# A change to a kernel

A Trainium2 kernel in Tile. Each change is traced through the code before it is run; then its result is given, and at the end why.

## The inputs

From the reference program:

~~~python
D_MODEL = 1024
BATCH = 1
SEQ = 1024
DEPTH = 1
N_HEADS = 8
HEAD_DIM = 64
ATT_WIDTH = N_HEADS * HEAD_DIM
PATTERNS = ((128, 1), (512, 4), (2048, 16))
SSM_GROUPS = 16
SSM_GROUP_CH = 16
SSM_WIDTH = SSM_GROUPS * SSM_GROUP_CH
SSM_STATE = 64
D_FF = 2048
CONV_W = 3
IN_WIDTH = 3 * ATT_WIDTH + SSM_WIDTH + 2 * D_MODEL
EPS = 1e-6
NEG_INF = -1e30
kernel_name = "gated_dilated_attn_s5_hybrid_block"
_drawn_inputs = setup_inputs
def setup_inputs(seed: int = 0) -> dict:
    key = jax.random.key(seed)
    ks = jax.random.split(key, 32)
    f32 = jnp.float32
    L, D, G, N, C = DEPTH, D_MODEL, SSM_GROUPS, SSM_STATE, SSM_GROUP_CH
    nrm = lambda k, shape, sc: jax.random.normal(k, shape, f32) * sc
    inp = {}
    inp["x"] = nrm(ks[0], (BATCH, SEQ, D), 1.0)
    inp["c"] = nrm(ks[1], (BATCH, D), 1.0)
    inp["w_ada"] = nrm(ks[2], (L, D, 6 * D), 0.5 * D ** -0.5)
    inp["b_ada"] = nrm(ks[3], (L, 6 * D), 0.02)
    inp["g_mix"] = 1.0 + nrm(ks[4], (L, D), 0.02)
    inp["w_in"] = nrm(ks[5], (L, D, IN_WIDTH), D ** -0.5)
    inp["b_gate"] = nrm(ks[6], (L, 2 * D), 0.02)
    inp["a_re"] = -0.5 + nrm(ks[7], (L, G, N), 0.01)
    inp["a_im"] = jnp.pi * jnp.arange(N, dtype=f32)[None, None, :] + nrm(ks[8], (L, G, N), 0.01)
    inp["log_dt"] = jax.random.uniform(ks[9], (L, G), f32, math.log(1e-3), math.log(1e-1))
    inp["b_re"] = nrm(ks[10], (L, G, N, C), (2 * C) ** -0.5)
    inp["b_im"] = nrm(ks[11], (L, G, N, C), (2 * C) ** -0.5)
    inp["c_re"] = nrm(ks[12], (L, G, C, N), (2 * N) ** -0.5)
    inp["c_im"] = nrm(ks[13], (L, G, C, N), (2 * N) ** -0.5)
    inp["d_skip"] = nrm(ks[14], (L, SSM_WIDTH), 1.0)
    inp["w_glu"] = nrm(ks[15], (L, SSM_WIDTH, SSM_WIDTH), SSM_WIDTH ** -0.5)
    inp["b_glu"] = nrm(ks[16], (L, SSM_WIDTH), 0.02)
    inp["w_proj_att"] = nrm(ks[17], (L, ATT_WIDTH, D), ATT_WIDTH ** -0.5)
    inp["w_proj_ssm"] = nrm(ks[18], (L, SSM_WIDTH, D), SSM_WIDTH ** -0.5)
    inp["w_out"] = nrm(ks[19], (L, D, D), D ** -0.5)
    inp["g_ffn"] = 1.0 + nrm(ks[20], (L, D), 0.02)
    inp["w_up"] = nrm(ks[21], (L, D, 2 * D_FF), D ** -0.5)
    inp["w_conv"] = nrm(ks[22], (L, CONV_W, D_FF), CONV_W ** -0.5)
    inp["b_conv"] = nrm(ks[23], (L, D_FF), 0.02)
    inp["w_down"] = nrm(ks[24], (L, D_FF, D), D_FF ** -0.5)
    inp["g_final"] = 1.0 + nrm(ks[25], (D,), 0.02)
    return inp
def setup_inputs(seed=0):
    import zlib
    import numpy as np
    out = dict(_drawn_inputs(seed))
    spreads = {}
    factors = {'b_ada': 3.139,
     'g_mix': 8.0,
     'b_gate': 8.0,
     'a_re': 64.0,
     'a_im': 64.0,
     'log_dt': 64.0,
     'b_re': 64.0,
     'b_im': 64.0,
     'c_re': 64.0,
     'c_im': 64.0,
     'b_glu': 30.879,
     'g_ffn': 8.0,
     'b_conv': 23.106,
     'g_final': 7.808}
    for name, (base, spread) in spreads.items():
        noise = np.random.default_rng([zlib.crc32(name.encode()), seed]).standard_normal(out[name].shape)
        drawn = base * np.exp(spread * noise) if base else spread * noise
        out[name] = __import__('jax').numpy.asarray(drawn.astype(out[name].dtype))
    for name, factor in factors.items():
        out[name] = (out[name] * factor).astype(out[name].dtype)
    return out
~~~

## The kernel

This version passes the check below. Parts that the changes do not touch are left out, as marked.

~~~python
import math
from contextlib import ExitStack
import numpy as np
import concourse.bass as bass
import concourse.tile as tile
from concourse import mybir
from concourse.masks import make_identity
F32 = mybir.dt.float32
R32 = mybir.dt.float32r
AF = mybir.ActivationFunctionType
OP = mybir.AluOpType
PSUM = bass.MemoryType.PSUM
P = 128
D = 1024
S = 1024
KT = D // P
HF = 512
NH = 8
HD = 64
G = 16
NS = 64
C = 16
ND = KT // 2
T = 8
J = S // T
# ... lines 26 to 36 left out
U2A, U2B = 7.5, 3.0
ADA1 = 8.0
FIN = 5.0
PREP = 4
ORD0 = ("a11", "s2", "a12", "s3", "s1", "s4", "a22")
AT0 = (-7, -7, -5, -5, -3, -3, 0)
MORE = (0, 1, 2)
QLOAD = ((-7, -7, -4, -3, -1, 1, 3), (-9, -8, -4, -2, 10, 0, 15))
QHI = ((-5, -3, 0, 2, 3, 5, 6), (-7, -5, -2, 0, 12, 2, 17))
# ... lines 46 to 52 stand in the diff
S5_LAG, S5_Y = 2.0, (3.0, 8.0)
LEVEL, LEVEL_COL, LO_LAG = 0.9, 0.007, 1.4
C_BADA, C_GMIX, C_GFFN, C_GFIN, C_BGATE, C_BGLU, C_BCONV, C_WCONV = 0, 48, 56, 64, 72, 88, 90, 106
NCOL = 154
TWO_PI = 2.0 * math.pi
PI_1 = 6.28125
PI_2 = float(np.float32(np.round((TWO_PI - PI_1) * 2 ** 20) / 2 ** 20))
PI_3 = TWO_PI - PI_1 - PI_2
MAGIC = 1.5 * 2.0 ** 23
PI_IN = 3.1415925
class Weights:
    def __init__(self, b, items):
        self.b, self.items = b, items
        self.raw, self.done, self.nl, self.ns = {}, {}, 0, 0
        self.slow, self.pending, self.held, self.second = False, None, {}, 0
        self.wide = self.limit = len(items)
    def _load_to(self, n):
        b = self.b
        while self.nl < min(n, self.limit):
            ap, cols = self.items[self.nl]
            second = self.nl % 2 == 1 and self.nl >= self.second
            if self.held.get(second, -1) >= self.ns:
# ... lines 75 to 79 left out
                t = b.raw.tile([P, 1024], F32, name="wraw", tag="wraw")
            b.nc.sync.dma_start(t[:, :cols], ap)
            self.raw[self.nl] = t
            self.nl += 1
    def _split_to(self, n):
        b, nc = self.b, self.b.nc
        while self.ns < min(n, len(self.items)):
            self.finish()
            self._load_to(self.ns + 1)
            cols = self.items[self.ns][1]
            raw = self.raw.pop(self.ns)
            if self.ns >= self.small and ((self.ns - self.small) % 3 == 0 or self.wide + 2 <= self.ns < self.wide + 4 or
                                          self.ns >= len(self.items) - 2):
                w = b.A([P, 2, 1024], R32, "whA")
            else:
                w = b.whl.tile([P, 2, 1024], R32, name="whl", tag="whl")
# ... lines 96 to 98 left out
            self.pending = self._parts(w, raw, cols, lo, 256 if self.slow else cols, self.ns)
            b.spawn(self.pending)
    def _parts(self, w, raw, cols, lo, step, n):
        nc = self.b.nc
        for c in range(0, cols, step):
            cs = slice(c, c + step)
            nc.scalar.activation(w[:, 0, cs], raw[:, cs], AF.Copy)
            if step == cols:
                yield LO_LAG
            lo.tensor_sub(w[:, 1, cs], raw[:, cs], w[:, 0, cs].bitcast(F32))
            if c + step == cols:
                self._load_to(n + 2)
            yield 0.8
    def finish(self):
        if self.pending is not None:
            self.b.drain(self.pending)
            for _ in self.pending:
                pass
            self.pending = None
    def get(self, i):
        self._split_to(i + 1)
        if self.ns == i + 1:
            self.finish()
        return self.done.pop(i)
    def prefetch(self, n):
        self._split_to(n)
class Builder:
    def __init__(self, tc, I, O):
        self.tc, self.nc, self.I, self.O = tc, tc.nc, I, O
        self.clock = 0.0
        self.bg = []
    def unit(self, us):
        self.clock += us
        for t in list(self.bg):
            while t in self.bg and t[1] <= self.clock:
                try:
                    t[1] = self.clock + next(t[0])
                except StopIteration:
                    self.bg.remove(t)
    def spawn(self, gen, delay=0.0):
        self.bg.append([gen, self.clock + delay])
    def drain(self, *gens):
        for t in list(self.bg):
            if not gens or t[0] in gens:
                for _ in t[0]:
                    pass
                self.bg.remove(t)
        if self.bg and not gens:
            self.drain()
    def ps(self, tag):
        return self.psum.tile([P, HF], F32, name="ps_" + tag, tag=tag, bufs={"mm": 2, "s": 2, "t": 2, "o": 2}[tag])
    def A(self, shape, dt, name="pgA"):
        return self.pgA.tile(shape, dt, name=name, tag="A")
    def B(self, shape, dt, name="pgB"):
        return self.pgB.tile(shape, dt, name=name, tag="B")
    def tp(self, dt=F32, shape=None):
        return self.tpp.tile(shape or [P, HF], dt, name="tp", tag="tp")
    def mm3(self, ps, wh, wl, xh, xl, first, last):
        nc = self.nc
        nc.tensor.matmul(ps, wh, xh, start=first, stop=False)
        nc.tensor.matmul(ps, wh, xl, start=False, stop=False)
        nc.tensor.matmul(ps, wl, xh, start=False, stop=last)
    def group(self, ps, w, kt, X, hf, c0=0):
# ... lines 162 to 166 left out
    def part(self, ps, w, x, cs):
        for k in range(KT // 2):
            xh, xl = x(k)
            ws = slice(k * P, (k + 1) * P)
            self.mm3(ps, w[:, 0, ws], w[:, 1, ws], xh[:, cs], xl[:, cs], k == 0, k == KT // 2 - 1)
            self.unit(0.65 * (cs.stop - cs.start) / HF)
    def run(self, gen):
        for us in gen:
            self.unit(us)
def body(tc, I, O, dbg=None):
    b = Builder(tc, I, O)
    nc = tc.nc
    with ExitStack() as ctx:
        ctx.enter_context(tc.manual_schedule())
        cst = ctx.enter_context(tc.tile_pool(name="cst", bufs=1))
        b.whl = ctx.enter_context(tc.tile_pool(name="whl", bufs=2))
        b.pgA = ctx.enter_context(tc.tile_pool(name="pgA", bufs=17))
        b.pgB = ctx.enter_context(tc.tile_pool(name="pgB", bufs=6))
        b.raw = ctx.enter_context(tc.tile_pool(name="raw", bufs=1))
        b.psum = ctx.enter_context(tc.tile_pool(name="psum", bufs=1, space=PSUM))
# ... lines 187 to 189 left out
        cols = cst.tile([P, NCOL], F32, name="cols")
        nc.sync.dma_start(cols, I["cols"])
        b.cols = cols
        pk = ExitStack()
        pkl = pk.enter_context(tc.tile_pool(name="pkl", bufs=1))
        KL = [pkl.tile([P, 2, S], R32, name=f"KL{i}") for i in range(2)]
# ... lines 196 to 199 left out
        pg1 = p1.enter_context(tc.tile_pool(name="pg1", bufs=1))
        b.tpp = p1.enter_context(tc.tile_pool(name="tp1", bufs=3))
        xs = [b.B([P, S], F32, "xk") if k < 6 else pg1.tile([P, S], F32, name=f"x{k}") for k in range(KT)]
        spar = cst.tile([P, 3, G], F32, name="spar")
        items = []
        for p in range(1, 4):
            items += [(I["wq"][p], 1024), (I["wk"][p], 1024)]
        items += [(I["wus"][1], 1024)]
        i_att = len(items) + 5
        att_order = "g0 g1 g2 p0 p1 p2 g3 p3 g4 p4 g5 p5 g6 p6 g7 p7".split()
        for it in att_order:
            m = int(it[1])
            items += [(I["wga"][m], 1024) if it[0] == "g" else (I["wpa"][m], 512)]
        i_mrg = len(items)
        merge_order = "g0 g1 g2 g3 glu g4 p0 g5 p2 g6 p4 g7 p6".split()
        for it in merge_order:
            items += [(I["wglu"], 512) if it == "glu" else (I["wgs"][int(it[1])], 1024) if it[0] == "g" else
                      (I["wps"][int(it[1]) // 2], 512)]
        i_out = len(items)
        items += [(I["wout"][m], 1024) for _ in range(2) for m in range(KT)]
        i_up = len(items)
        items += [(I["wup"][j], 1024) for j in (0, FT // 2, FT, FT + FT // 2)]
        W = Weights(b, items)
        W.wide, W.small, W.vec = i_up, i_out, i_mrg + 4
        W.second = i_att
        ident = cst.tile([P, P], F32, name="ident")
        make_identity(nc, ident)
        b.nones = cst.tile([P, P], F32, name="nones")
        nc.vector.memset(b.nones, -1.0)
        b.epsc = cst.tile([P, 1], F32, name="epsc")
        nc.vector.memset(b.epsc, EPS)
        mod = cst.tile([P, 48], F32, name="mod")
        gs1 = cst.tile([P, KT], F32, name="gs1")
        gs2 = cst.tile([P, KT], F32, name="gs2")
        mcol = cst.tile([P, 16, 4], F32, name="mcol")
# ... lines 235 to 237 left out
        for _ in range(WARM):
            nc.tensor.matmul(wps[:, :P], b.nones, b.nones, start=True, stop=True)
        halves = [slice(0, HF), slice(HF, S)]
        rr = pg1.tile([P, S], F32, name="rr")
        rows, raws = {}, {}
        def load_row(j):
            if j % 2 == 0:
                page = b.A([P, 2, D], F32, "ada")
                rows[j], rows[j + 1] = page[:, 0], page[:, 1]
            nc.sync.dma_start(rows[j], I["wada"][j * P:(j + 1) * P])
        def load_w(i):
            t = b.raw.tile([P, 1024], F32, name="wraw", tag="wraw") if i % 2 else \
                pg1.tile([P, 1024], F32, name="wvx", tag="wvx")
            src = I["w0"][i] if i < 4 else I["wv"][i - 4]
            for cs in halves if i == 0 else [slice(0, 1024)]:
                nc.sync.dma_start(t[:, cs], src[:, cs])
# ... lines 254 to 260 stand in the diff
        def split_hi(i):
            raw = raws.pop(i)
            w = b.whl.tile([P, 2, 1024], R32, name="whl", tag="whl") if i == 1 else b.A([P, 2, 1024], R32, "whA")
            nc.scalar.activation(w[:, 0], raw, AF.Copy)
            return w, lambda: nc.vector.tensor_sub(w[:, 1], raw, w[:, 0].bitcast(F32))
        def xg_hi(k, parts):
            if k not in xg:
                xg[k] = b.A([P, 2, S], R32, "xg")
            for hs in parts:
                nc.scalar.activation(xg[k][:, 0, hs], xs[k][:, hs], AF.Copy, scale=gs1[:, k:k + 1])
        def row_dot(j):
            row = rows.pop(j)
            ada_dot(nc, mod, j, row, csil)
        def load_x(k):
            load_row(KT + k)
            nc.sync.dma_start(xs[k], I["xT"][k])
            if k in (0, 1):
                load_w(k)
        for k in range(3):
# ... lines 280 to 298 stand in the diff
                w, low = split_hi(k // 2)
                w0.append(w)
            row_dot(KT + k)
            nc.vector.tensor_scalar(gs1[:, k:k + 1], mod[:, KT + k:KT + k + 1], base[:, k:k + 1],
                                    cols[:, C_GMIX + k:C_GMIX + k + 1], op0=OP.add, op1=OP.mult)
            xg_hi(k, [slice(0, S)])
            if low:
                low()
        def prep_b(k, parts=(slice(0, S),)):
            for hs in parts:
                nc.vector.scalar_tensor_tensor(xg[k][:, 1, hs], xs[k][:, hs], gs1[:, k:k + 1],
                                               xg[k][:, 0, hs].bitcast(F32), op0=OP.mult, op1=OP.subtract)
        def prep_first():
            row_dot(KT)
            nc.vector.tensor_scalar(gs1[:, 0:1], mod[:, KT:KT + 1], base[:, 0:1], cols[:, C_GMIX:C_GMIX + 1],
                                    op0=OP.add, op1=OP.mult)
            xg_hi(0, halves[:1])
            raw = raws.pop(0)
            w = b.whl.tile([P, 2, 1024], R32, name="whl", tag="whl")
            w0.append(w)
            for hs in halves:
                nc.scalar.activation(w[:, 0, hs], raw[:, hs], AF.Copy)
                if hs.start == 0:
                    xg_hi(0, halves[1:])
            low = lambda hs: nc.vector.tensor_sub(w[:, 1, hs], raw[:, hs], w[:, 0, hs].bitcast(F32))
            prep_b(0, halves[:1])
            low(halves[0])
            prep_b(0, halves[1:])
            return lambda: low(halves[1])
        def root(_):
            q, r = ssq[:, 0], ssq[:, 1]
            nc.scalar.activation(r, q, AF.Abs_reciprocal_sqrt, bias=b.epsc, scale=1.0 / D)
            t = b.tp()[:, :KT]
# ... lines 332 to 337 stand in the diff
            for i in range(4):
                nc.scalar.activation(diag[h2][:, i * P:(i + 1) * P], ident, AF.Copy, scale=ssq[:, 1, 4 * h2 + i:4 * h2 + i + 1])
        def spread_b(h2):
# ... lines 341 to 348 stand in the diff
        load_x(3)
        prep_a(1)
        rest()
        for k in range(KT):
            if k + 4 < KT:
# ... lines 354 to 375 stand in the diff
                w = w0[k // 2][:, :, o + t * P:o + (t + 1) * P]
# ... lines 377 to 435 stand in the diff
            nc.scalar.activation(x, x, AF.Identity, bias=bias0[:, t:t + 1])
            return x
        usd = [b.dram.tile([P, T, J], F32, name=f"usd{q}") for q in range(2)]
        ur = {}
        V = []
        def put_v(t):
            if not V:
# ... lines 443 to 452 stand in the diff
            QK[p] = (qs, kh, KL[p % 2])
        def put_q(p, hf, ps):
            qs, hs = QK[p][0], halves[hf]
            nc.scalar.activation(qs[0:64, 0, hs], ps[0:64], AF.Copy, scale=-0.125)
            nc.scalar.activation(qs[64:128, 1, hs], ps[64:128], AF.Copy, scale=-0.125)
            yield 0.7
            nc.vector.scalar_tensor_tensor(qs[64:128, 0, hs], ps[0:64], -0.125, qs[0:64, 0, hs].bitcast(F32),
                                           op0=OP.mult, op1=OP.subtract)
            yield 1.3
            nc.vector.scalar_tensor_tensor(qs[0:64, 1, hs], ps[64:128], -0.125, qs[64:128, 1, hs].bitcast(F32),
                                           op0=OP.mult, op1=OP.subtract)
        def put_k(p, hf, ps):
            (_, kh, kl), hs = QK[p], halves[hf]
            nc.scalar.activation(kh[0:64, 0, hs], ps[0:64], AF.Copy)
            nc.scalar.activation(kh[64:128, 1, hs], ps[64:128], AF.Copy)
# ... lines 468 to 470 left out
            nc.vector.tensor_sub(kl[64:128, 1, hs], ps[64:128], kh[64:128, 1, hs].bitcast(F32))
            yield 0.7
            nc.vector.tensor_copy(kh[64:128, 0, hs], kh[0:64, 0, hs].bitcast(F32))
            yield 0.7
            nc.vector.tensor_copy(kh[0:64, 1, hs], kh[64:128, 1, hs].bitcast(F32))
        def put_us(m, hf, ps):
            if hf == 0:
                ur[m] = b.B([P, T, J], F32, "usr")
            nc.scalar.activation(ur[m][:, :, hf * 64:(hf + 1) * 64], ps.rearrange("p (j t) -> p t j", t=T), AF.Copy)
# ... lines 480 to 516 stand in the diff
                        W.prefetch(k // 3)
                o = (k % 2) * 512
                for t in range(4 * hf, 4 * hf + 4):
# ... lines 520 to 528 stand in the diff
        pS = p2.enter_context(tc.tile_pool(name="pS", bufs=1))
        b.tpp = p2.enter_context(tc.tile_pool(name="tp2", bufs=2))
        near = b.B([P, 2, HF], F32, "near")
        far = pS.tile([P, HF], F32, name="far")
# ... lines 533 to 540 stand in the diff
        del us0, x
        def U(k, hf):
            return u[k][:, 0, hf * HF:(hf + 1) * HF], u[k][:, 1, hf * HF:(hf + 1) * HF]
        iw = 0
        def gen_qk(p):
            i = iw + 2 * (p - 1)
            qk_tiles(p)
            for j, put in enumerate((put_q, put_k)):
                w = W.get(i + j)
                W.prefetch(i + j + 2)
                for hf in range(2):
                    ps = b.ps("mm")
                    yield from b.group(ps, w, KT, U, hf)
                    b.spawn(put(p, hf, ps))
        def gen_us():
            i = iw + 6
            w = W.get(i)
# ... lines 558 to 561 left out
        Oat = []
# ... lines 563 to 569 left out
        def Oa(k, hf):
            return Oat[k][:, 0, hf * HF:(hf + 1) * HF], Oat[k][:, 1, hf * HF:(hf + 1) * HF]
        def gen_3a():
            for n, it in enumerate(att_order):
# ... lines 574 to 576 left out
                w = W.get(iw3 + n)
                W.prefetch(iw3 + n + 2)
                if it[0] == "g" and m % 2 == 0:
                    Tm.append(b.A([P, 2, S], F32, "Tm"))
                tm = Tm[m // 2][:, m % 2]
                for hf in range(2):
                    hs = slice(hf * HF, (hf + 1) * HF)
                    if it[0] == "g":
                        ps = b.ps("mm")
                        yield from b.group(ps, w, KT, U, hf)
                        nc.scalar.activation(tm[:, hs], ps, AF.Sigmoid, bias=cols[:, C_BGATE + m:C_BGATE + m + 1])
                    else:
                        ps = b.ps("s")
                        yield from b.group(ps, w, 4, Oa, hf)
# ... lines 591 to 597 stand in the diff
        pk.close()
        if dbg == "att":
            for p in range(4):
                for q in range(2):
                    nc.sync.dma_start(O["dbg"][p, q], Oat[p][:, q].bitcast(F32))
            return
        b.raw2 = ctx.enter_context(tc.tile_pool(name="raw2", bufs=1))
        p3 = ExitStack()
        pC = p3.enter_context(tc.tile_pool(name="pC", bufs=3))
# ... lines 607 to 613 left out
        coeff = s5_coefficients(nc, spar, pw, ff, AA, b.tp()[:, :8 * G].rearrange("p (i g) -> p i g", g=G))
        s5 = S5(b, I, pw, ff, AA, ident, usd, pC1, zs, cols)
        b.spawn(s5.chain(coeff))
        b.run(fill)
        Oat = None
        iw = iw3 + 2 * KT
        h = []
        def load_h(m):
            ht = b.B([P, S], F32, "h") if m < 6 else b.E([P, S], F32, "h")
            nc.sync.dma_start(ht, I["xT"][m])
            h.append(ht)
        merged, sgs = [], {}
        def gate_ssm(m, wg):
            if m % 2 == 0:
                page = b.A([P, 2, S], F32, "sg")
                sgs[m], sgs[m + 1] = page[:, 0], page[:, 1]
            sig = sgs[m]
            for hf in range(2):
                ps = b.ps("mm")
                b.run(b.group(ps, wg, KT, U, hf))
                nc.scalar.activation(sig[:, hf * HF:(hf + 1) * HF], ps, AF.Sigmoid,
                                     bias=cols[:, C_BGATE + KT + m:C_BGATE + KT + m + 1])
# ... lines 636 to 638 left out
        def proj_ssm(m0, wp, more):
            for e in range(2):
                merged.append(b.A([P, 2, S], R32, "merged"))
            for hf in range(2):
                hs = slice(hf * HF, (hf + 1) * HF)
                for e in range(2):
# ... lines 645 to 651 left out
                    nc.scalar.activation(mt[:, 0, hs], t, AF.Copy)
                    for fn in lows:
                        fn()
                    lows[:] = [lambda mt=mt, t=t, hs=hs: nc.vector.tensor_sub(mt[:, 1, hs], t, mt[:, 0, hs].bitcast(F32))]
                more()
            del sgs[m0], sgs[m0 + 1]
        def gen_ada():
            order = list(range(16, 24)) + list(range(32, 40))
            ld = []
            for n in range(len(order) + 2):
                if n < len(order):
                    ld.append(b.B([P, D], F32, "adaB"))
                    nc.scalar.dma_start(ld[n], I["wada"][order[n] * P:(order[n] + 1) * P])
                yield 1.6
                if n >= 2:
                    ada_dot(nc, mod, order[n - 2], ld[n - 2], csl)
                yield 1.6
        def add_bias(j0, j1):
            nc.vector.tensor_add(mod[:, j0:j1], mod[:, j0:j1], cols[:, C_BADA + j0:C_BADA + j1])
        def gen_ada2(j0, pace, ahead):
            page = b.A([P, 2, D], F32, "cpage")
            load_c(b, page[:, 0])
            ld = []
            def load():
                ld.append(b.A([P, 2, D], F32, "ada2"))
                wa = I["wada"]
# ... lines 678 to 691 left out
        for n, it in enumerate(merge_order):
            w = W.get(iw + n)
            if it == "glu":
                b.drain()
# ... lines 696 to 708 left out
            else:
                if n == len(merge_order) - 1:
                    b.drain()
# ... lines 712 to 715 left out
        b.drain()
        for fn in lows:
# ... lines 718 to 821 left out
        def gen_ada1(j0, pace):
            page = b.A([P, 2, D], F32, "ada1")
# ... lines 824 to 831 left out
        for hf in range(2):
# ... lines 833 to 841 left out
            if hf == 0:
                b.drain(ga2)
            b.spawn(gen_u2b() if hf else gen_u2a(), U2B if hf else U2A)
        edge = cst.tile([P, 2, 2], F32, name="edge")
        page = {}
# ... lines 847 to 924 left out
        def add(n, name):
            a11, a12, a21, a22 = [raws[n][e][:, q * HF:(q + 1) * HF] for e in range(2) for q in range(2)]
            v = nc.vector
            if n not in scr:
                scr[n] = b.whl.tile([P, 4, HF], F32, name="scr", tag="whl")
            if name == "s2":
                v.tensor_add(scr[n][:, 0], a21, a22)
                v.tensor_sub(scr[n][:, 1], scr[n][:, 0], a11)
            elif name == "s3":
                v.tensor_sub(scr[n][:, 2], a11, a21)
            elif name == "s4":
                v.tensor_sub(scr[n][:, 3], a12, scr[n][:, 1])
        def prep(n, name):
            if name[0] == "a":
                src = raws[n][int(name[1]) - 1][:, int(name[2]) * HF - HF:int(name[2]) * HF]
            else:
                src = scr[n][:, int(name[1]) - 1]
# ... lines 942 to 952 left out
        def at(p, fn, *a):
# ... lines 954 to 1012 left out
        ws = [W.get(i_up), W.get(i_up + 1)]
        page[0] = b.A([P, 2, S], F32, "f")
# ... lines 1015 to 1018 left out
        for hf in range(2):
# ... lines 1020 to 1047 left out
        hp = {}
# ... lines 1049 to 1080 left out
        def finish(n, e, hf, c, hs=None):
# ... lines 1082 to 1092 left out
            last = j == ND - 1 and (hf == 1 or e == 1)
# ... lines 1094 to 1103 left out
        def product(n, name, ps, first, cs=slice(0, HF), keep=False):
            a, o = prods[name]
            w, x = half[n, a] if keep else half.pop((n, a)), op(o)
            for k in range(KT // 2):
                xh, xl = x(k)
                ws = slice(k * P, (k + 1) * P)
# ... lines 1110 to 1135 left out
                bank[n, "A"] = b.ps("mm")
# ... lines 1137 to 1191 left out
        b.drain()
# ... lines 1193 to 1212 left out
def rms_of(b, acc, ends):
    ps = b.ps("o")[:, :acc.shape[-1]]
    b.nc.tensor.matmul(ps, b.nones, acc, start=True, stop=False)
    for n, x in enumerate(ends):
        b.nc.tensor.matmul(ps, b.nones, x, start=False, stop=n == len(ends) - 1)
    list(rsqrt_of(b, acc, ps))
def rsqrt_of(b, r, ps):
    nc = b.nc
    nc.scalar.activation(r, ps, AF.Abs_reciprocal_sqrt, bias=b.epsc, scale=-1.0 / D)
    t = b.tp()[:, :r.shape[-1]]
    nc.scalar.activation(t, r, AF.Square, scale=math.sqrt(0.5 / D))
    yield
    nc.vector.scalar_tensor_tensor(t, ps, -EPS * D, t, op0=OP.add, op1=OP.mult)
    nc.vector.scalar_tensor_tensor(r, t, 1.5, r, op0=OP.add, op1=OP.mult)
def mod_a(nc, hi, x, t, gs, r, sh):
    nc.vector.scalar_tensor_tensor(t, x, gs, r, op0=OP.mult, op1=OP.mult)
    nc.scalar.activation(hi, t, AF.Identity, bias=sh)
def mod_b(nc, hi, lo, t, sh):
    nc.vector.scalar_tensor_tensor(lo, t, sh, hi.bitcast(F32), op0=OP.add, op1=OP.subtract)
def load_c(b, t):
    c = b.I["c"]
    b.nc.sync.dma_start(t, bass.AP(tensor=c.tensor, offset=c.offset, ap=[[0, P], [1, D]]))
def silu_of(b, page):
    b.nc.scalar.activation(page[:, 1], page[:, 0], AF.Sigmoid)
    b.nc.vector.tensor_mul(page[:, 1], page[:, 1], page[:, 0])
    return page[:, 1]
def ada_dot(nc, mod, j, a, csil):
    nc.vector.tensor_tensor_reduce(out=a, in0=a, in1=csil, op0=OP.mult, op1=OP.add, scale=1.0, scalar=0.0,
                                   accum_out=mod[:, j:j + 1])
def cmul(nc, orr, oi, ar, ai, br, bi, t0, t1):
    v = nc.vector
    v.tensor_mul(t0, ar, br)
    v.tensor_mul(t1, ai, bi)
    v.tensor_sub(orr, t0, t1)
    v.tensor_mul(t0, ar, bi)
    v.tensor_mul(t1, ai, br)
    v.tensor_add(oi, t0, t1)
def s5_coefficients(nc, spar, pw, ff, AA, sc):
    v, a = nc.vector, nc.scalar
    lr, li, ld = spar[:, 0], spar[:, 1], spar[:, 2]
    dt, mag, ang, kk, rr, sn, cn, t0 = [sc[:, i] for i in range(8)]
    t1, den, nr, hh = dt, rr, kk, ang
    yield 1.5
    a.activation(dt, ld, AF.Exp)
    v.tensor_mul(t0, lr, dt)
    a.activation(mag, t0, AF.Exp)
    v.tensor_mul(ang, li, dt)
    v.tensor_scalar(kk, ang, 1.0 / TWO_PI, MAGIC, op0=OP.mult, op1=OP.add)
    v.tensor_scalar(kk, kk, -MAGIC, None, op0=OP.add)
    v.scalar_tensor_tensor(rr, kk, -PI_1, ang, op0=OP.mult, op1=OP.add)
    v.scalar_tensor_tensor(rr, kk, -PI_2, rr, op0=OP.mult, op1=OP.add)
    v.scalar_tensor_tensor(rr, kk, -PI_3, rr, op0=OP.mult, op1=OP.add)
    v.tensor_scalar(rr, rr, PI_IN, -PI_IN, op0=OP.min, op1=OP.max)
    a.activation(sn, rr, AF.Sin)
    a.activation(hh, rr, AF.Sin, scale=0.5)
    yield 1.5
    v.tensor_mul(t0, hh, hh)
    v.tensor_scalar(cn, t0, -2.0, 1.0, op0=OP.mult, op1=OP.add)
# ... lines 1271 to 1274 left out
    v.tensor_scalar(nr, pw[:, 0, 1], -1.0, None, op0=OP.add)
    ni = pw[:, 1, 1]
    v.tensor_mul(t0, lr, lr)
    v.tensor_mul(t1, li, li)
    v.tensor_add(den, t0, t1)
    v.reciprocal(den, den)
    v.tensor_mul(t0, nr, lr)
    v.tensor_mul(t1, ni, li)
    v.tensor_add(t0, t0, t1)
    v.tensor_mul(ff[:, 0], t0, den)
    v.tensor_mul(t0, ni, lr)
    v.tensor_mul(t1, nr, li)
    v.tensor_sub(t0, t0, t1)
    v.tensor_mul(ff[:, 1], t0, den)
    yield 1.5
    for n in (1, 2, 4):
        t0, t1 = sc[:, 0:n], sc[:, 4:4 + n]
        bc = [pw[:, i, n:n + 1].to_broadcast([P, n, G]) for i in range(2)]
        cmul(nc, pw[:, 0, n + 1:2 * n + 1], pw[:, 1, n + 1:2 * n + 1], pw[:, 0, 1:n + 1], pw[:, 1, 1:n + 1],
             bc[0], bc[1], t0, t1)
        yield 1.5
    v.tensor_copy(AA[:, :, 0], pw[:, :, 8])
    for l in range(6):
        cmul(nc, AA[:, 0, l + 1], AA[:, 1, l + 1], AA[:, 0, l], AA[:, 1, l], AA[:, 0, l], AA[:, 1, l],
# ... lines 1299 to 1305 stand in the diff
    def load_near(h):
        nc.sync.dma_start(near[:, h % 2], b.I["bt"][h, :, HF:])
    def chunks(i):
        return [(i + 1) * P] if i < 4 else [(i - 3) * P, HF]
    later = {}
    def score(step, job, e, c):
        p, h2, j = job
        i = 2 * j + e
        if e == 0 and c == 0:
            hd = 2 * p + h2
            if j == 0:
                if hd > 0:
                    nc.sync.dma_start(far, b.I["bt"][hd, :, :HF])
            if j == 1 and hd + 1 < NH:
                load_near(hd + 1)
            st[job] = pS.tile([P, (4 * j + 3) * P], F32, name=f"S{j}", tag=f"S{j}")
        qs, kh, kl = QK[p]
# ... lines 1323 to 1328 left out
        ps = b.ps("s")
        qsl = slice(i * P, (i + 1) * P)
        nc.tensor.matmul(ps[:, :ch[c]], qs[:, h2, qsl], kh[:, h2, k0:k1], start=True, stop=False)
        nc.tensor.matmul(ps[:, :ch[c]], qs[:, h2, qsl], kl[:, h2, k0:k1], start=False, stop=True)
        mc = mcol[:, (h2 * 4 + j) * 2 + e]
        nc.vector.tensor_tensor_reduce(out=tl[:, k0:k1], in0=ps[:, :ch[c]],
                                       in1=near[:, h2, (3 - i) * P + k0:(3 - i) * P + k1] if i < 4 else
                                       (near[:, h2, (3 - i) * P + k0:(3 - i) * P + k1] if c else
                                        far[:, (7 - i) * P + k0:(7 - i) * P + k1]),
                                       op0=OP.add, op1=OP.min, scale=1.0, scalar=3e38, accum_out=mc[:, c:c + 1])
        if c == len(ch) - 1:
            if c == 1:
                nc.vector.tensor_tensor(mc[:, 0:1], mc[:, 0:1], mc[:, 1:2], op=OP.min)
            def soft():
                nc.scalar.activation(tl, tl, AF.Exp, bias=mc[:, 0:1], scale=-1.0, accum_out=mc[:, 2:3])
            def norm():
                nc.vector.reciprocal(mc[:, 3:4], mc[:, 2:3])
                nc.gpsimd.tensor_scalar(tl, tl, mc[:, 3:4], 0.0, op0=OP.mult, op1=OP.add)
            later.setdefault(step + 1, []).append(soft)
            later.setdefault(step + 2, []).append(norm)
# ... lines 1349 to 1352 left out
    def transpose(step, g):
        job, jj = blist[g]
        p, h2, j = job
        sl = st[job]
        tps = b.ps("t")
        o1 = (2 * j + 1) * P
        last = jj == j
        src = [2 * jj * P, o1 + 2 * jj * P]
        src += [o1 + (2 * jj + 1) * P] if last else [(2 * jj + 1) * P, o1 + (2 * jj + 1) * P]
        for n, o in enumerate(src):
            nc.tensor.transpose(tps[:, n * P:(n + 1) * P], sl[:, o:o + P], ident)
        w = len(src) * P
        pt = b.B([P, 2, HF], R32, "PT")
        nc.scalar.activation(pt[:, 0, :w], tps[:, :w], AF.Copy)
        later.setdefault(step + 1, []).insert(
            0, lambda: nc.vector.tensor_sub(pt[:, 1, :w], tps[:, :w], pt[:, 0, :w].bitcast(F32)))
        PT[g] = pt
    def pv(g):
        job, jj = blist[g]
        p, h2, j = job
        pt = PT.pop(g)
# ... lines 1374 to 1376 left out
        last = jj == j
        for q in range(2):
            nc.tensor.matmul(o[:, 0:256], V[p][:, 2 * jj, h2], pt[:, q, 0:256], start=(jj == 0 and q == 0), stop=False)
        for q in range(2):
            if last:
                nc.tensor.matmul(o[:, P:256], V[p][:, 2 * jj + 1, h2], pt[:, q, 256:384], start=False, stop=q == 1)
            else:
                nc.tensor.matmul(o[:, 0:256], V[p][:, 2 * jj + 1, h2], pt[:, q, 256:512], start=False, stop=False)
        if last:
            if h2 == 0 and j == 0:
                Oat.append(b.A([P, 2, S], R32, "Oat"))
# ... lines 1388 to 1394 stand in the diff
            del ops[job]
    nb = len(blist)
    cpos = 0
    fills = 0
    lead = LEAD
    for g in range(-lead, nb):
        for fn in later.pop(g, []):
            fn()
        want = (g + lead + 3) * FILL_PACE
# ... lines 1404 to 1407 left out
        while fills < want:
            us = next(fill)
            if us is None:
                fills = 10 ** 9
            else:
                b.unit(us)
# ... lines 1414 to 1416 left out
        while cpos < len(clist) and cpos < (g + lead + 1) * SCORE_PACE - 1e-6:
# ... lines 1418 to 1421 left out
    while fills < 10 ** 9:
        us = next(fill)
        if us is None:
            break
        b.unit(us)
class S5:
    def __init__(self, b, I, pw, ff, AA, ident, usd, pool, zs, cols):
        self.b, self.I, self.pw, self.ff, self.AA, self.ident, self.usd = b, I, pw, ff, AA, ident, usd
        self.pool, self.zs, self.cols = pool, zs, cols
        self.z, self.yd = {}, {}
    def chain(self, coeff):
        b, nc, I = self.b, self.b.nc, self.I
# ... lines 1434 to 1436 left out
        nc.scalar.dma_start(bc, I["sbc"])
        dsk = self.pool.tile([C, G], F32, name="dsk")
        nc.scalar.dma_start(dsk, I["dsk"])
# ... lines 1440 to 1442 left out
        for rows, x in ((top, bc[0:64, 2:4]), (low, bc[64:P, 1:3])):
            v.tensor_scalar(x, x, -1.0, None, op0=OP.mult)
        BX, CX, CY, BY = [bc[:, i] for i in range(4)]
        dg = self.pool.tile([C, G, C], F32, name="dg")
        v.tensor_mul(dg, self.ident[0:C, None, 0:C].to_broadcast([C, G, C]), dsk[:, :, None].to_broadcast([C, G, C]))
        fb = [ff[:, i, :, None].to_broadcast([P, G, C]) for i in range(2)]
        t = b.tp()
        t0 = t[:, 0:256].rearrange("p (g c) -> p g c", g=G)
        t1 = t[:, 256:512].rearrange("p (g c) -> p g c", g=G)
        v.tensor_mul(t0, BX, fb[0])
        v.tensor_mul(t1, BY, fb[1])
        v.tensor_add(bb[:, 0], t0, t1)
        v.tensor_mul(t0, BY, fb[0])
        v.tensor_mul(t1, BX, fb[1])
        v.tensor_sub(bb[:, 1], t0, t1)
        yd = [b.dram.tile([P, 8, J], F32, name=f"yd{q}") for q in range(2)]
        yield 1.5
        U8 = [b.B([P, 8, J], F32, "U8") for _ in range(2)]
        def load_u8():
            for q in range(2):
                for t in range(T):
                    src = self.usd[q][:, t].rearrange("(g c) j -> c g j", c=C)
                    bl = T - 1 - t
                    nc.scalar.dma_start(U8[q][bl * C:(bl + 1) * C], src)
                    if t % 2:
                        yield 1.0
        b.spawn(load_u8())
        Vt = b.A([P, G, T, C], F32, "Vt")
        tt = b.C([P, S], F32, "tt")
        tw = tt.rearrange("p (g t c) -> p g t c", g=8, t=T)
        W1T = {}
        ready = set()
# ... lines 1475 to 1513 left out
        L, TP = {}, {}
# ... lines 1515 to 1520 left out
        def scan(q):
            gs = slice(8 * q, 8 * q + 8)
            for l, j0, cnt in sweep:
                d = 1 << l
                dst = L[q][:, :, j0::2 * d][:, :, :cnt]
                src = L[q][:, :, j0 - d::2 * d][:, :, :cnt]
# ... lines 1527 to 1583 left out
        nc.scalar.activation(w, w, AF.Sigmoid, scale=2.0 * math.sqrt(2.0 / math.pi))
# ... lines 1585 to 1615 left out
def bias_table():
    p = np.arange(P)[:, None]
    d = p - np.arange(S)[None] + (S - P)
    mult = (d <= 128).astype(np.int64) + ((d % 4 == 0) & (d <= 512)) + ((d % 16 == 0) & (d <= 2048))
# ... lines 1620 to 1625 left out
def layout(x, c, w_ada, b_ada, g_mix, w_in, b_gate, a_re, a_im, log_dt, b_re, b_im, c_re, c_im, d_skip,
           w_glu, b_glu, w_proj_att, w_proj_ssm, w_out, g_ffn, w_up, w_conv, b_conv, w_down, g_final):
    A = np.ascontiguousarray
# ... lines 1629 to 1635 left out
    w0 = np.concatenate([win[:, :P], win[:, aw:aw + P], win[:, 3 * aw:3 * aw + G * C]], axis=1)
# ... lines 1637 to 1661 left out
def kernel(**inputs):
# ... lines 1663 to 1666 left out
    I = {k: nc.dram_tensor("in_" + k, v.shape, mybir.dt.from_np(v.dtype), kind="ExternalInput").ap()
# ... lines 1668 to 1674 left out
~~~

## The check

Each version is built for the chip and then run in the instruction-level simulator with its race detector on. The run must end, and the outputs must be finite and agree with the reference within bounds. A version can fail by a data race, a semaphore race, a deadlock, NaN or inf, wrong values, a read of memory that it has not written, or a refusal by the build. The simulator fills memory that was never written with NaN and refuses most reads of bytes that still belong to an earlier tile. Tile gives a tile its slot at its first write; tiles of one tag take their slots in the order in which the code first writes them, while other ready work may be reordered; a deadlock over slots is found when the kernel is built.

## Change 1, to the kernel above

~~~diff
--- before.py
+++ after.py
@@ -46,7 +46,8 @@
 EPS = 1e-6
 BIG = 1e30
 WARM = 31
-DOTS = ((4, 5), (5, 1), (5, 4), (6, 0), (6, 2), (6, 4), (6, 6), (7, 1))
+DOTS = ((7, 1), (7, 4))
+U_PACE = 1.5
 A2PACE, A2AHEAD, A2DELAY = 8.0, 2, 0.0
 LEAD, FILL_PACE, SCORE_PACE = 9, 1.55, 1.2
 SLOW_PACE, LAST_PACE, SLOW_END = 1.52, 0.5, 60
@@ -254,7 +255,7 @@
             raws[i] = t
         def split_w(i):
             raw = raws.pop(i)
-            w = b.whl.tile([P, 2, 1024], R32, name="whl", tag="whl") if i == 5 else b.A([P, 2, 1024], R32, "whA")
+            w = b.whl.tile([P, 2, 1024], R32, name="whl", tag="whl") if i == 7 else b.A([P, 2, 1024], R32, "whA")
             nc.scalar.activation(w[:, 0], raw, AF.Copy)
             nc.vector.tensor_sub(w[:, 1], raw, w[:, 0].bitcast(F32))
             return w
@@ -280,19 +281,20 @@
             load_x(k)
         nc.sync.dma_start(spar, I["spar"])
         xnp = {}
-        ssq = pg1.tile([P, 2, KT], F32, name="ssq")
+        ssq = pg1.tile([P, 3, KT], F32, name="ssq")
         b0 = {k: b.ps(tag) for k, tag in zip(((1, 0), (2, 0), (0, 0), (3, 0), (1, 1), (2, 1), (0, 1)),
                                              ("s", "s", "t", "t", "mm", "mm", "o"))}
         w0, xg = [], {}
         base = pg1.tile([P, KT], F32, name="base")
         nc.vector.tensor_scalar(base, cols[:, KT:2 * KT], 1.0, None, op0=OP.add)
         def load_xn(n):
-            if n in (0, 2):
+            if n % 2 == 0:
                 page = b.A([P, 2, D], F32, "xn")
                 xnp[n], xnp[n + 1] = page[:, 0], page[:, 1]
-            nc.sync.dma_start(xnp[n % 4], I["xn"][n])
+            nc.sync.dma_start(xnp[n], I["xn"][n])
         def square(n):
-            nc.scalar.activation(xnp[n % 4], xnp[n % 4], AF.Square, accum_out=ssq[:, 0, n:n + 1])
+            x = xnp.pop(n)
+            nc.scalar.activation(x, x, AF.Square, accum_out=ssq[:, 0, n:n + 1])
         def prep_a(k):
             low = None
             if k % 2 == 0:
@@ -332,6 +334,7 @@
             nc.scalar.activation(t, r, AF.Square, scale=math.sqrt(0.5 / D))
             nc.vector.scalar_tensor_tensor(t, q, EPS * D, t, op0=OP.add, op1=OP.mult)
             nc.vector.scalar_tensor_tensor(r, t, -1.5, r, op0=OP.add, op1=OP.mult)
+            nc.vector.tensor_scalar(ssq[:, 2], r, -1.0, None, op0=OP.mult)
         diag = {}
         def spread_a(h2):
             diag[h2] = b.tp()
@@ -341,8 +344,14 @@
             ps = b.ps("o")
             nc.tensor.matmul(ps, b.nones, diag.pop(h2), start=True, stop=True)
             nc.scalar.activation(rr[:, halves[h2]], ps, AF.Copy)
+        t0, t0_pages = {}, []
+        def keep(i, ps):
+            if not t0_pages:
+                t0_pages.extend(b.A([P, 4, HF], F32, "t0") for _ in range(2))
+            t0[i] = t0_pages[i[0] // 2][:, 2 * (i[0] % 2) + i[1]]
+            nc.scalar.activation(t0[i], ps, AF.Copy)
         late = {}
-        for fn, at in ((row_dot, DOTS), (root, ((7, 0),)), (spread_a, ((7, 2),))):
+        for fn, at in ((row_dot, DOTS), (root, ((7, 2),))):
             for a, kn in enumerate(at):
                 late.setdefault(kn, []).insert(0, (fn, a))
         rest = prep_first()
@@ -354,22 +363,22 @@
                 load_x(k + 4)
                 if k + 4 in (4, 6):
                     load_w((k + 4) // 2)
-            if 3 <= k < 7:
-                load_row(2 * k - 6)
-                load_row(2 * k - 5)
-            if 2 <= k < 6:
-                for n in (2 * k - 4, 2 * k - 3):
-                    if n > 3:
-                        square(n - 4)
-                    load_xn(n)
+            for n in {2: (0, 1), 3: (2, 3), 4: (4, 5), 5: (6, 7)}.get(k, ()):
+                load_xn(n)
+            for n in {4: (0, 1), 5: (2, 3), 6: (4, 5)}.get(k, ()):
+                square(n)
+            if k == 5:
+                load_w(4)
+            for n in {5: (0, 1), 6: (2, 3)}.get(k, ()):
+                load_row(n)
             if k + 1 < KT:
                 prep_b(k + 1)
             if k + 2 < KT:
                 prep_a(k + 2)
             elif k == 6:
-                for n in range(4, KT):
+                for n in (6, 7):
                     square(n)
-                load_w(4)
+                wv = [split_w(4)]
                 load_w(5)
             o = (k % 2) * 512
             for n, ((t, hf), ps) in enumerate(b0.items()):
@@ -377,59 +386,68 @@
                 for fn, a in late.get((k, n), []):
                     fn(a)
                 b.mm3(ps, w[:, 0], w[:, 1], xg[k][:, 0, halves[hf]], xg[k][:, 1, halves[hf]], k == 0, k == KT - 1)
+                if k == KT - 1:
+                    keep((t, hf), ps)
                 b.unit(0.65)
-            del xg[k]
-        spread_b(0)
+        b0.clear()
+        del ps
         b.drain()
-        u = []
-        t0 = {}
-        for e in range(2):
-            page = b.A([P, 4, HF], F32, "t0")
-            for j in range(4):
-                t0[2 * e + j // 2, j % 2] = page[:, j]
-        del page
+        t0_pages.clear()
+        u = [xg[k] for k in range(KT)]
+        xg.clear()
         def scale_r(*ii):
             for i in ii:
-                nc.vector.tensor_mul(t0[i], b0.pop(i), rr[:, halves[i[1]]])
+                nc.vector.tensor_mul(t0[i], t0[i], rr[:, halves[i[1]]])
         def u_a(k, hf):
             hs = halves[hf]
             mod_a(nc, u[k][:, 0, hs], xs[k][:, hs], xs[k][:, hs], gs1[:, k:k + 1], rr[:, hs], mod[:, k:k + 1])
         def u_b(k, hf):
             hs = halves[hf]
             mod_b(nc, u[k][:, 0, hs], u[k][:, 1, hs], xs[k][:, hs], mod[:, k:k + 1])
-        def u_half(k, hf, *between):
-            u_a(k, hf)
-            scale_r(*between)
-            u_b(k, hf)
-        nc.vector.tensor_add(mod[:, 0:KT], mod[:, 0:KT], cols[:, 0:KT])
+        taken = set()
+        def gen_u():
+            last = None
+            for hf in range(2):
+                for k in range(KT):
+                    while (k, hf) not in taken:
+                        yield 0.6
+                    u_a(k, hf)
+                    if last:
+                        u_b(*last)
+                    if last and last[1]:
+                        xs[last[0]] = None
+                    last = k, hf
+                    yield U_PACE
+            yield 0.7
+            u_b(*last)
+            xs[last[0]] = None
         shl = pg1.tile([P, KT, 2], R32, name="shl")
-        nc.vector.tensor_copy(shl[:, :, 0], mod[:, 0:KT])
-        nc.vector.tensor_sub(shl[:, :, 1], mod[:, 0:KT], shl[:, :, 0].bitcast(F32))
-        wv = [split_w(4)]
-        load_w(6)
-        bps = b.ps("o")
-        for k in range(KT):
-            o = (k % 2) * 512
-            w = w0[k // 2][:, :, o:o + 512]
-            nc.tensor.matmul(bps[0:2], shl[:, k], w[:, 0], start=k == 0, stop=False)
-            nc.tensor.matmul(bps[0:1], shl[:, k, 0:1], w[:, 1], start=False, stop=k == KT - 1)
-        del w
-        w0 = None
-        u.append(b.A([P, 2, S], R32, "u"))
-        u_half(0, 0, (1, 0))
-        u.append(b.A([P, 2, S], R32, "u"))
-        u_half(1, 0, (2, 0))
-        scale_r((0, 0), (3, 0))
-        brow = b.tp()
-        nc.scalar.activation(brow[0:2], bps[0:2], AF.Copy)
+        brow, bps = {}, {}
         bias0 = pg1.tile([P, 4], F32, name="bias0")
-        def bias_cols():
-            cps = b.ps("o")
-            for t in range(4):
-                nc.tensor.transpose(cps[:, 2 * t:2 * t + 2], brow[0:2, t * P:(t + 1) * P], ident[0:2, 0:2])
-            bcp = pg1.tile([P, 8], F32, name="bcp")
-            nc.scalar.activation(bcp, cps[:, 0:8], AF.Copy)
-            nc.vector.tensor_add(bias0, bcp[:, 0::2], bcp[:, 1::2])
+        vb = cst.tile([P, 8], F32, name="vb")
+        def shift():
+            nc.vector.tensor_add(mod[:, 0:KT], mod[:, 0:KT], cols[:, 0:KT])
+            nc.vector.tensor_copy(shl[:, :, 0], mod[:, 0:KT])
+            nc.vector.tensor_sub(shl[:, :, 1], mod[:, 0:KT], shl[:, :, 0].bitcast(F32))
+        def rows_of(n, ws, tag="o"):
+            ps = b.ps(tag)
+            for k in range(KT):
+                o = (k % 2) * 512
+                w = ws[k // 2][:, :, o:o + 512]
+                nc.tensor.matmul(ps[0:2], shl[:, k], w[:, 0], start=k == 0, stop=False)
+                nc.tensor.matmul(ps[0:1], shl[:, k, 0:1], w[:, 1], start=False, stop=k == KT - 1)
+                b.unit(0.43)
+            brow[n] = b.tp()
+            nc.scalar.activation(brow[n][0:2], ps[0:2], AF.Copy)
+        def bias_cols(n, width, out, tag="o"):
+            cps = b.ps(tag)
+            row = brow.pop(n)
+            for t in range(HF // width):
+                nc.tensor.transpose(cps[:width, 2 * t:2 * t + 2], row[0:2, t * width:(t + 1) * width], ident[0:2, 0:2])
+            bcp = b.tp()
+            m = 2 * HF // width
+            nc.scalar.activation(bcp[:width, :m], cps[:width, :m], AF.Copy)
+            nc.vector.tensor_add(out[:width], bcp[:width, 0:m:2], bcp[:width, 1:m:2])
         QK = {}
         def add_bias0(t, hf):
             x = t0.pop((t, hf))
@@ -443,10 +461,11 @@
                 V.extend(b.A([P, 8, 2, P], R32, "V") for _ in range(4))
             src = vps[t].rearrange("p (h d) -> p h d", h=8)
             for p in range(4):
-                nc.scalar.activation(V[p][:, t, :, 0:HD], src[:, 2 * p:2 * p + 2], AF.Copy)
-            yield
+                nc.scalar.activation(V[p][:, t, :, 0:HD], src[:, 2 * p:2 * p + 2], AF.Copy, scale=ssq[:, 2, t:t + 1])
+            yield 0.7
             for p in range(4):
-                nc.vector.tensor_sub(V[p][:, t, :, HD:P], src[:, 2 * p:2 * p + 2], V[p][:, t, :, 0:HD].bitcast(F32))
+                nc.vector.scalar_tensor_tensor(V[p][:, t, :, HD:P], src[:, 2 * p:2 * p + 2], ssq[:, 2, t:t + 1],
+                                               V[p][:, t, :, 0:HD].bitcast(F32), op0=OP.mult, op1=OP.subtract)
         def qk_tiles(p):
             qs = b.A([P, 2, S], R32, "QS")
             kh = b.A([P, 2, S], R32, "KH")
@@ -480,37 +499,54 @@
             if hf == 1:
                 nc.scalar.dma_start(usd[m], ur.pop(m))
         vps = [b.ps(t) for t in ("s", "s", "t", "t")]
+        puts = []
         for hf in range(2):
             for k in range(KT):
                 if hf == 0:
-                    if k % 2 == 0 and k < 6:
-                        wv.append(split_w(5 + k // 2))
-                        if k == 0:
-                            load_w(7)
-                    if 1 < k + 1 < KT:
-                        u.append(b.A([P, 2, S], R32, "u"))
-                        u_half(k + 1, 0, *{3: [(1, 1)], 4: [(2, 1)], 5: [(0, 1)]}.get(k, []))
                     if k == 0:
+                        load_w(6)
+                        load_row(4)
+                        load_row(5)
+                        spread_a(0)
+                        row_dot(2)
+                        row_dot(3)
+                        wv.append(split_w(5))
+                    if k == 1:
+                        load_w(7)
+                        load_row(6)
+                        load_row(7)
+                        spread_b(0)
                         spread_a(1)
-                    if k == 1:
+                        row_dot(4)
+                        scale_r((1, 0))
+                        row_dot(5)
+                    if k == 2:
                         spread_b(1)
+                        wv.append(split_w(6))
+                        row_dot(6)
+                        scale_r((2, 0))
+                        row_dot(7)
+                        shift()
+                        b.spawn(gen_u(), 0.5)
+                    if k == 3:
+                        scale_r((0, 0))
+                    if k == 4:
+                        rows_of("u", w0)
+                        w0.clear()
+                        wv.append(split_w(7))
                     if k == 5:
-                        bias_cols()
+                        scale_r((3, 0), (1, 1))
+                    if k == 6:
+                        bias_cols("u", P, bias0)
+                        scale_r((2, 1))
                     if k == 7:
-                        u_half(0, 1)
-                        u_a(1, 1)
+                        scale_r((0, 1))
                 else:
                     if k == 0:
                         qk_tiles(0)
                     put = put_q(0, k, add_bias0(0, k)) if k < 2 else put_k(0, k - 2, add_bias0(1, k - 2)) if k < 4 \
                         else put_v(k - 4)
-                    if k + 1 < KT:
-                        u_b(k + 1, 1)
-                    next(put)
-                    if k + 2 < KT:
-                        u_a(k + 2, 1)
-                    list(put)
-                    xs[k] = None
+                    b.spawn(put)
                     if k == 3:
                         us0 = [(t - 2, hf, add_bias0(t, hf)) for t, hf in ((2, 0), (2, 1), (3, 0))]
                     if k in (3, 6):
@@ -520,9 +556,15 @@
                     b.mm3(vps[t], u[k][:, 0, t * P:(t + 1) * P], u[k][:, 1, t * P:(t + 1) * P],
                           wv[k // 2][:, 0, o:o + 512], wv[k // 2][:, 1, o:o + 512], k == 0, k == KT - 1)
                     b.unit(0.65)
+                taken.add((k, hf))
             if hf == 0:
                 del xnp
                 vps += [b.ps(t) for t in ("mm", "mm", "o", "o")]
+        b.drain()
+        for t in range(4, 8):
+            list(put_v(t))
+        rows_of("v", wv, "s")
+        bias_cols("v", HD, vb, "s")
         p1.close()
         wv = None
         p2 = ExitStack()
@@ -533,8 +575,6 @@
         nc.sync.dma_start(near[:, 0], I["bt"][0, :, HF:])
         nc.sync.dma_start(far, I["bt"][0, :, :HF])
         W.prefetch(1)
-        for t in range(4, 8):
-            list(put_v(t))
         for x in us0:
             put_us(*x)
         t0.clear()
@@ -591,7 +631,7 @@
                         nc.vector.tensor_mul(tm[:, hs], ps, tm[:, hs])
         fill = gen_fill()
         W.slow = True
-        attention(b, V, QK, Oat, pS, near, far, ident, mcol, fill)
+        attention(b, V, QK, Oat, pS, near, far, ident, mcol, vb, fill)
         W.finish()
         W.slow = False
         p2.close()
@@ -1299,7 +1339,7 @@
              sc[:, 0], sc[:, 1])
         yield 1.5
     v.tensor_scalar(AA[64:P, 1], AA[64:P, 1], -1.0, None, op0=OP.mult)
-def attention(b, V, QK, Oat, pS, near, far, ident, mcol, fill):
+def attention(b, V, QK, Oat, pS, near, far, ident, mcol, vb, fill):
     nc = b.nc
     jobs = [(p, h2, j) for p in range(4) for h2 in range(2) for j in range(4)]
     st = {}
@@ -1388,7 +1428,8 @@
             t = b.tp()
             hp = slice(64 * h2, 64 * h2 + 64)
             nc.scalar.activation(t[0:64, 0:256], o[64:128, 0:256], AF.Copy)
-            nc.vector.tensor_add(t[hp, 256:512], o[0:64, 0:256], t[0:64, 0:256])
+            nc.vector.scalar_tensor_tensor(t[hp, 256:512], o[0:64, 0:256], vb[0:64, 2 * p + h2:2 * p + h2 + 1], t[0:64, 0:256],
+                                           op0=OP.add, op1=OP.add)
             oo = Oat[p][hp, :, 2 * j * P:(2 * j + 2) * P]
             nc.scalar.activation(oo[:, 0], t[hp, 256:512], AF.Copy)
             nc.gpsimd.tensor_sub(oo[:, 1], t[hp, 256:512], oo[:, 0].bitcast(F32))
~~~

### Trace

1. The diff, hunk by hunk.
   - Constants: `DOTS` shrinks to two entries and `U_PACE` is new.
   - `split_w`: the one V weight in tag `whl` is now i=7; i=4, 5, 6 go to `b.A` (pgA, one tag, `bufs=17`).
   - Statistics: `ssq` gains a third row; `xn` pages are made per pair and popped by `square`.
   - `root` writes `ssq[:, 2]`; `keep` copies seven PSUM tiles into two "t0" pages of pgA.
   - k loop: loads and squares move, and `split_w(4)` comes at k=6.
   - After the loop: `u` becomes the eight `xg` pages, rewritten in place by `gen_u`, which `taken` gates. `rows_of` is new, and so is `vb` (cst, [P, 8]); `bias_cols` now takes arguments.
   - `put_v` scales by `ssq[:, 2]`.
   - V loop: work is spread over k, puts are spawned, and after it come `put_v(4..7)` and `rows_of("v", wv, "s")`.
   - `attention` takes `vb` and adds it to the output.

2. Sign of the scale. `root` forms r = (t - 1.5) * r, which is negative, so `ssq[:, 2]` = -r is the positive reciprocal root. `spread_b` multiplies the negative `ssq[:, 1]` by `nones` = -1 and gets a positive `rr`. `ssq[:, 0]` is complete once squares 6 and 7 are emitted at k=6; `root` comes at (7, 2). The written bytes precede the reads.

3. Is V still right without the shift? The V matmul reads x*g from `xg`, each row is scaled by its r in `put_v`, and the shift times wv is added after attention. `norm` divides by the row sum, so probabilities sum to 1 and a constant row passes through. `bias_cols("v", HD, vb, "s")` runs 8 transposes, m = 16, and writes `vb[:64]`, column h; attention reads column 2p+h2 on partitions 0 to 63. The values agree.

4. Could `gen_u` overwrite u too early? `u_a(k, hf)` is emitted only after `taken.add((k, hf))`, which follows the four mm3 of that half. For hf=0 these read columns 0 to 511, the half then rewritten. This closes. In the final `rows_of`, only `shl` and the weights are read, not u.

5. New operands. `scalar_tensor_tensor` in attention reads one PSUM tensor `o`, one SBUF tensor `t`, and a [64, 1] SBUF scalar at partition 0. The Trainium skill's PSUM page allows VectorE one PSUM tensor input, and pointer scalars do not count. The same holds for the new form in `put_v`. Both are legal.

6. PSUM tags in the V loop. `vps` takes both "s" and both "t" slots; b0's tiles were all read by `keep`. The "o" users `spread_b`, `rows_of("u")` and `bias_cols("u")` are done inside hf=0, before `vps` 6 and 7 use "o" in hf=1. `rows_of("v")` takes "s", so its first matmul needs every read of vps[0] or vps[1] to be finished.

7. pgA, early part, counting pages with an access still to come.
   - At the end of k=5: two xn pages, row page (0,1), w0[2], w0[3], eight xg: 13, and possibly one for `csil`, whose lines are left out.
   - k=6: squares end both xn pages, row page (2,3) and wv4 arrive: 13, or 14.
   - k=7: two t0 pages arrive and the row dots 0 and 1 end one row page: 14, or 15.
   - hf=0, k=1: wv5 and row pages (4,5) and (6,7) are in, (2,3) is gone: eight u, w0[2], w0[3], wv4, wv5, two t0, two row pages = 16, or 17 with `csil`. This fits either way.
   - k=2: row dots 4 and 5 are done, so wv6 takes the place of (4,5). k=4: `rows_of("u", w0)` is the last read of w0[2] and w0[3].

8. pgA, hf=1. Entering: u 8, wv4, wv5, wv6 (3), t0 2 = 13. At k=0 `qk_tiles(0)` adds QS and KH = 15; these are written by the puts for k=0 to 3. At k=4 `put_v(0)` does `V.extend(b.A(...) for _ in range(4))`, and its first four ACT copies write V[0] to V[3]. What has ended by then? t0 page 0 holds t=0 and 1, read by `put_q` and `put_k`: it ends. t0 page 1 holds t=2 and 3; `us0` keeps (2,0), (2,1), (3,0), and `put_us(*x)` reads them only after `p1.close()`, so it lives.

9. Do the wv pages end? Before the change, wv4 ended after k=1 of hf=1 and wv5 was in `whl`. The old count at V was u 8, wv6, wv7, t0 1, QS, KH, V 4 = 17, exactly the pool. Now `rows_of("v", wv, "s")` reads all four weights after the loop, so wv4, wv5 and wv6 remain live. The count is 8 + 3 + 1 + 2 + 4 = 18 against 17 slots. V[0], V[1] and V[2] fit; V[3] has no slot.

10. Could a slot come free while the V[3] copy waits? The u pages are read by `gen_qk` later, and QS and KH by the scores later still. t0 page 1 is freed by `put_us`, an ACT copy behind the blocked one in the written order that `tc.manual_schedule()` keeps. wv4 is freed by the PE matmuls of `rows_of("v")`. Those write a new "s" tile, and both "s" slots are vps[0] and vps[1]. vps[0] is still to be read by the blocked V[3] copy, and vps[1] by `put_v(1)`, whose ACT copies come after it and write the same V pages. So V[3] waits on wv4's readers, these wait on an "s" slot, and that waits on V[3]: a closed cycle.

11. Is the cycle dependent on timing? Reordering other ready work does not help: the "s" slots need the V[3] write itself, and each remaining page's reader is behind it by data. It holds on every schedule.

12. `whl`, two slots. wv7 lives to `rows_of("v")`, and `W.prefetch(k // 3)` at k=3 and k=6 asks for item 0 and item 1, making three live tiles. That ACT write waits on wv7's PE reads. Taken alone those could run, since vps[0] and vps[1] are read by then on ACT. This place adds pressure but is not needed for the failure.

13. Weighing: arithmetic, operands and the in-place u rewrite hold. The eighteenth live page in the 17-slot pgA, with the "s" tag closing the loop, is certain on every schedule and is met at the build. The forecast is a deadlock over slots.

Verdict before the run: it deadlocks (chance of passing: 6 in 100).

### Result

The version deadlocked.

~~~text
DeadlockException: Deadlock detected!
Tile V_776 (needed by I-780, InstActivation from kernel.py::464) is waiting for a slot of tag 'A' of pool 'pgA' (bufs=17); all of that tag's slots are held by KH_674, QS_673, V_773, V_774, V_775, t0_432, whA_402, whA_487, whA_533, xg_178, xg_191, xg_204, xg_233, xg_269, xg_301, xg_334, xg_371.
Tile wraw_845 (needed by I-846, InstDMACopy from kernel.py::82) is waiting for a slot of tag 'wraw' (without tag= or offset=, a tile's tag is its name) of pool 'raw' (bufs=1); all of that tag's slots are held by wraw_763.
Tile ps_s_906 (needed by I-907, InstMatmult from kernel.py::437) is waiting for a slot of tag 's' of pool 'psum' (bufs=2); all of that tag's slots are held by ps_s_471, ps_s_472.
If the tiles on a line above must be live at the same time, raise bufs= for their tag or give some of them another tag.
  line 1711, in kernel: with tile.TileContext(nc) as tc:
~~~

## Trying a fix

Steps 8 to 10 found it. V_776 is V[3]; tag 'A' of 'pgA' (bufs=17) holds eight xg, whA_402, whA_487, whA_533, t0_432, QS_673, KH_674 and V_773 to V_775. ps_s_906, of `rows_of("v", wv, "s")`, waits for ps_s_471 and ps_s_472. That call must read wv before V is written, on a free PSUM slot.

~~~diff
--- before.py
+++ after.py
@@ -539,7 +539,9 @@
                     if k == 6:
                         bias_cols("u", P, bias0)
+                        rows_of("v", wv)
                         scale_r((2, 1))
                     if k == 7:
                         scale_r((0, 1))
+                        bias_cols("v", HD, vb)
                 else:
                     if k == 0:
@@ -564,6 +566,4 @@
         for t in range(4, 8):
             list(put_v(t))
-        rows_of("v", wv, "s")
-        bias_cols("v", HD, vb, "s")
         p1.close()
         wv = None
~~~

At hf=0, k=6 all four wv weights and `shl` exist, and the "o" slots pass on through ACT copies before vps 6 and 7. In hf=1, wv4 ends at k=1 and wv5 at k=3, so V meets 8 + 1 + 1 + 2 + 4 = 16 pages of 17. Three tp tiles suffice. Weight item 1 waits in `whl` for wv7, whose last reads at k=7 need nothing behind it. A fault later on, masked by the deadlock, is the remaining risk. Chance of passing: 84 in 100.

The patched version passed the check.

The build now finds slots for all pages, and the check passes; the patched version was not run on a chip. The patch cures the fault for the check and keeps every part of the change. It gives up only the late place of the V shift rows, now among the first half's V matmuls. "That call must read `wv` before V is written" is too strong by the count: keeping one weight in a pool other than `pgA` and `whl` would also lower it to 17, which was not run. In `whl` a second V weight read by the late call would take the slot that weight item 0 needs at k=3, ahead of the V copies on ACT.

## Why change 1 failed

A page holds its slot until its last access in the trace, so a reader added behind a group of first writes keeps its operands' slots through them unless it can run before them. If one of those writes can get no slot until that reader has run, and the reader's own PSUM slot waits for that write, the cycle closes. The rule is inferred from the count of the kernel that passed before the change, which kept its `wv` list; the message does not state it.

That kernel was protected because the V loop held the last reads of the weights, so `wv` 4 and `wv` 5 were finished before the first writes of V. On the patched version the shift rows are read in the first half, which leaves the loop as last reader again.

On a chip. The build stops while the instructions are being ordered, so no program exists and nothing reaches a chip.

The trace in hindsight. The forecast of a deadlock over slots was right. Steps 8 to 10 decided it and hold: the message prints as many holders as step 9 gives the pool slots, with one more `V` tile waiting, and it prints step 10's wait on tag "s" too. Step 11 is false where it puts every remaining reader behind the V[3] copy by data: the `put_us` copies that still read `t0_432` take nothing from `V`, and step 10 has them behind it only by the order on ACT. The cycle still holds on every schedule for that page, since `tc.manual_schedule()` fixes the order on ACT. Step 7 left a possible `csil` page open because its lines are left out; the holder list shows no such page at the failure. The `whl` pressure of step 12 is not among the waits printed. The patched version keeps `wv` 7 in `whl` and the same `W.prefetch(k // 3)`, but its last reader is then the V loop itself.

To carry over. When a change adds a later reader to weight pages in a shared tag, recount the live pages of that tag at the next group of first writes, and, if the tag does not have slots for all of them, check whether the new reader waits on those writes, through its own PSUM slot, its operands or the order on its engine.
